# A change to a kernel

A Trainium2 kernel in raw Bass. Each change is traced through the code before it is run; then its result is given, and at the end why.

## The inputs

From the reference program:

~~~python
D_MODEL = 1024
BATCH = 1
SEQ = 2048
DEPTH = 1
DEC_BATCH = 8
DEC_SEQ = 1
PAST_LEN = 8192
PAGE_SIZE = 128
HEAD_DIM = 64
D_MIX = D_MODEL
A_HEADS = (D_MIX // 2) // HEAD_DIM
A_KV_HEADS = 1
B_HEADS = (D_MIX - A_HEADS * HEAD_DIM) // HEAD_DIM
B_KV_HEADS = 2
IDX_HEADS = 8
IDX_DIM = 64
TOPK_MAX = 256
ROPE_DIM = HEAD_DIM // 4
IDX_ROPE_DIM = IDX_DIM // 4
ROPE_THETA = 500000.0
N_META = 16
D_FF = ((8 * D_MODEL + 3 * 256 - 1) // (3 * 256)) * 256
Q_BLOCK = 128
LN_EPS = 1e-5
ALPHA = (2.0 * DEPTH) ** 0.25
BETA = (8.0 * DEPTH) ** -0.25
FORGET_BIAS_INIT = 3.0
FORGET_W_SCALE = 0.5
IN_SIZES = (A_HEADS * HEAD_DIM, A_KV_HEADS * HEAD_DIM, A_KV_HEADS * HEAD_DIM,
            IDX_HEADS * IDX_DIM, IDX_DIM, IDX_HEADS,
            B_HEADS * HEAD_DIM, B_KV_HEADS * HEAD_DIM, B_KV_HEADS * HEAD_DIM, B_HEADS)
N_IN = sum(IN_SIZES)
kernel_name = 'hybrid_dsa_fox_decode_step'
~~~

The reference program's inputs, by name, type and shape:

~~~text
x_prompt: float32 [1, 2048, 1024]
x_sample: float32 [8, 1, 1024]
cache_a_kv: float32 [1, 640, 128, 2, 1, 64]
cache_idx_k: float32 [1, 640, 128, 64]
cache_b_kv: float32 [1, 640, 128, 2, 2, 64]
cache_b_logf: float32 [1, 640, 128, 8]
page_table: int32 [8, 64]
meta: float32 [16, 1024]
ln_emb_g: float32 [1024]
ln_emb_b: float32 [1024]
w_in: float32 [1, 1024, 2000]
b_forget: float32 [1, 8]
w_o: float32 [1, 1024, 1024]
ln1_g: float32 [1, 1024]
ln1_b: float32 [1, 1024]
w_gate: float32 [1, 1024, 2816]
w_up: float32 [1, 1024, 2816]
w_down: float32 [1, 2816, 1024]
ln2_g: float32 [1, 1024]
ln2_b: float32 [1, 1024]
~~~

## The kernel

This version passes the check below. Parts that the changes do not touch are left out, as marked.

~~~python
from contextlib import ExitStack
import numpy as np
import concourse.bass as bass
from concourse import mybir
F32 = mybir.dt.float32
F32R = mybir.dt.float32r
I32 = mybir.dt.int32
ALU = mybir.AluOpType
ACT = mybir.ActivationFunctionType
AX = mybir.AxisListType
ds = bass.ds
P = 128
D = 1024
KD = D // P
N_META, SEQ, N_SAMPLE = 16, 2048, 8
TOTAL = N_META + SEQ
ALL = TOTAL + N_SAMPLE
TILES = -(-ALL // P)
ROWS = TILES * P
HD = 64
HEADS = 8
PAST, PAGE = 8192, 128
PAGES = PAST // PAGE
TOPK = 256
ROPE = 16
# ... lines 26 to 35 left out
def wait_alone(eng, semaphore, value):
    eng.wait_ge(semaphore, value)
# ... lines 38 to 41 left out
        self.eng, self.sem, self.n, self.base = eng, sem, 0, 0
# ... lines 43 to 45 left out
    def wait(self):
        self.eng.wait_ge(self.sem, self.base + self.n)
# ... lines 48 to 64 left out
def project(nc, X, RT, W_IN, LN_G, LN_B, BF, CONST, PN, QTA, QTB, KTD, HN, keep):
    ident, ones = keep["ident"], keep["ones"]
    with ExitStack() as ctx:
        def sb(name, shape, dt=F32):
            return ctx.enter_context(nc.sbuf_tensor(name, shape, dt))
        def sem(name):
            return ctx.enter_context(nc.semaphore(name))
# ... lines 72 to 145 left out
        block = ctx.enter_context(nc.Block())
        @block.sync
        def _(sp):
# ... lines 149 to 154 left out
            def load(t, p, i):
# ... lines 156 to 158 left out
                sp.dma_start(x_in[p][:], X[ds(t * P, P), :]).then_inc(x_here[p], 16)
                sp.dma_start(rt[p][:], RT[ds(t * P, P), :]).then_inc(x_here[p], 16)
# ... lines 161 to 165 left out
        def _(pool):
# ... lines 167 to 173 left out
            def stage(t, p, i):
                wait_alone(pool, h_done, t + 1)
                pool.dma_start(HN[ds(t * P, P), :], x_in[p][:]).then_inc(h_stored[p], 16)
                wait_alone(pool, lf_done, t + 1)
                pool.dma_start(PN[ds(t * P, P), :], pn[p][:]).then_inc(pn_stored[p], 16)
# ... lines 179 to 188 left out
            def store_q(t):
                wait_alone(pool, q_evac, 5 * (t + 1))
                pool.dma_start(QTA[ds(t * P, P), :], qaiT[:].rearrange("p a b c -> p (a b c)")).then_inc(q_stored, 16)
                pool.dma_start(QTB[ds(t * AUG, AUG), :], qbT[:].rearrange("p a b c -> p (a b c)")).then_inc(q_stored, 16)
                m, at = (N_META, 0) if is_first(t) else (P, t * P - (P - N_META))
                pool.dma_start(KTD[0:2, :, ds(at, m)].rearrange("a p n -> p a n"), kT[:, 0:2, 0:m]).then_inc(k_stored, 16)
                pool.dma_start(KTD[2:4, 0:AUG, ds(at, m)].rearrange("a p n -> p a n"), kT[0:AUG, 2:4, 0:m]).then_inc(k_stored, 16)
# ... lines 196 to 263 left out
        def _(act):
            def tile(t, p, i):
# ... lines 266 to 271 left out
                for j in range(PROJ_CHUNKS):
                    act.wait_ge(proj_ps, t * PROJ_CHUNKS + j + 1)
                    act.activation(pn[p][:, j * PROJ_W:(j + 1) * PROJ_W], pP[:, j, 0:PROJ_W], ACT.Copy).then_inc(pn_done, 1)
# ... lines 275 to 279 left out
                act.activation(sp_e[:], az[:], ACT.Exp, scale=-1.0).then_inc(act_own, 1)
# ... lines 281 to 285 left out
            def copy_h(t, p):
# ... lines 287 to 289 left out
                act.activation(hT[p][:].rearrange("p a b -> p (a b)"), pT[:].rearrange("p a b -> p (a b)"),
                               ACT.Copy).then_inc(hT_done, 1)
            def copy_q(t):
                if not is_first(t):
                    act.wait_ge(q_stored, 32 * t)
                for b in (0, 1, 3, 4):
# ... lines 296 to 299 left out
                    act.activation(out.rearrange("p a b -> p (a b)"), pQ[0:rows, b % 2, :], ACT.Copy).then_inc(q_evac, 1)
# ... lines 301 to 307 left out
        def _(v):
            ch = Chain(v, dve)
            def norm(t, p, turn):
                v.wait_ge(x_here[p], 32 * (turn + 1))
# ... lines 312 to 382 left out
BITS = 32
def count_at_least(v, out, x, cand, cnt):
    return v.tensor_scalar(out, x, cand.bitcast(F32), 0.0, ALU.is_ge, ALU.add, accum_out=cnt)
# ... lines 386 to 398 left out
    yield v.tensor_scalar(ties, x, least, 0.0, ALU.is_gt, ALU.add, accum_out=cnt)
# ... lines 400 to 406 left out
SPAN = 1024
TURNED = 4
class Tally:
    def __init__(self, first=0):
        self.n, self.base, self.outer = first, 0, []
    def at(self, more=0):
        return self.base + (self.n + more)
    def add(self, k=1):
        self.n += k
    def enter(self, turn, per):
        self.outer.append((self.n, self.base))
        self.base = self.base + turn * per
# ... lines 419 to 422 left out
def wait(eng, semaphore, value):
    if not isinstance(value, int) or value > 0:
        wait_alone(eng, semaphore, value)
def spans(width):
    parts = -(-width // SPAN)
    each = -(-width // (16 * parts)) * 16
    return [(c, min(each, width - c)) for c in range(0, width, each)]
QT = SEQ // P
def width(t):
    return (t + 1) * P + N_META
def attend(nc, PN, QTA, QTB, KTD, MASK, MT, keep):
    ident = keep["ident"]
    LATE = 32
    with ExitStack() as ctx:
        def sb(name, shape, dt=F32):
            return ctx.enter_context(nc.sbuf_tensor("at_" + name, shape, dt))
        def sem(name):
            return ctx.enter_context(nc.semaphore(name))
        ka_high = sb("ka_high", [P, TOTAL], F32R)
        ka_low = sb("ka_low", [P, TOTAL], F32R)
        ki_high = sb("ki_high", [P, TOTAL], F32R)
        ki_low = sb("ki_low", [P, TOTAL], F32R)
        kbT = sb("kbT", [P, 2, TOTAL])
        va = sb("va", [P, QT + 1, HD])
        vb = sb("vb", [P, QT + 1, 2 * HD])
        q_raw = sb("q_raw", [P, HEADS, P])
        q_a = sb("q_a", [P, HEADS, P], F32R)
        q_i = sb("q_i", [P, HEADS, P], F32R)
        qbT = sb("queries_b", [AUG, 2, 4, P])
        wi = [sb(f"wi{p}", [P, HEADS]) for p in range(2)]
        mask = sb("mask", [P, TOTAL])
        scores = [sb(f"scores{p}", [P, TOTAL]) for p in range(2)]
        cand = sb("cand", [P, 1], I32)
# ... lines 456 to 462 stand in the diff
        den = sb("den", [P, 2 * HEADS])
        rden = sb("rden", [P, 2 * HEADS])
        rsum = sb("rsum", [P, 2, P])
        mixT = sb("mixT", [P, 8, P])
        S = [ctx.enter_context(nc.psum_tensor(f"S{b}", [P, SPAN], F32)) for b in range(2)]
        tr = [ctx.enter_context(nc.psum_tensor(f"tr{b}", [P, 4, P], F32)) for b in range(2)]
        pv = [ctx.enter_context(nc.psum_tensor(f"pv{b}", [P, 2, P], F32)) for b in range(2)]
        kb_here = [sem(f"kb_here{part}") for part in range(2)]
        k_here = [sem(f"k_here{step}") for step in range(4)]
        k_split = sem("k_split")
        v_here = [sem(f"v_here{part}") for part in range(2)]
        raw_here = sem("raw_here")
        q_split = sem("q_split")
        qb_here = sem("qb_here")
        wi_here = sem("wi_here")
# ... lines 478 to 483 stand in the diff
        exp_done = sem("exp_done")
        tr_full = sem("tr_full")
        tr_copied = sem("tr_copied")
        pv_step = sem("pv_step")
        norm_step = sem("norm_step")
        rden_done = sem("rden_done")
        mix_stored = sem("mix_stored")
        COUNTS = ("full", "relu", "acc", "topk", "ttr", "exp", "tr", "pvs", "norm")
        FIRST_TOPK = TOPK // P - 1
# ... lines 493 to 495 left out
        def units(t):
            return len(spans(width(t)))
        def weighed(t, g):
            t, g = t + g // 4, g % 4
            return 4 * sum(range(2, t + 2)) + (g + 1) * (t + 2)
        def turned(t, g):
            return weighed(t, g) + max(0, 4 * t + g + 1)
        def has_next_scores(t):
# ... lines 504 to 513 stand in the diff
            return mask[:, TOTAL - width(t):TOTAL]
        def load_keys(queue, to, k, signal, first, last):
            rows = to.shape[0]
            queue.dma_start(to[:, first:last], KTD[k, 0:rows, first:last]).then_inc(signal, 16)
        block = ctx.enter_context(nc.Block())
        @block.sync
        def _(sp):
            def load_raw(t, a):
# ... lines 522 to 528 stand in the diff
            def load_wi(t, p):
                sp.dma_start(wi[p][:], PN[ds((t + 1) * P, P), WI:WI + HEADS]).then_inc(wi_here, 16)
            def store_mix(t):
# ... lines 532 to 559 stand in the diff
                    sp.dma_start(to[N_META:P, 0], PN[P:2 * P - N_META, c]).then_inc(v_here[0], 16)
                    sp.dma_start(to[:, 1], PN[2 * P - N_META:3 * P - N_META, c]).then_inc(v_here[0], 16)
            for t in range(QT):
                tile(t)
            wait(sp, norm_step, 4 * QT)
            store_mix(QT - 1)
            sp.wait_ge(mix_stored, 16 * QT)
        @block.gpsimd
        def _(pool):
            def split(q, turn):
                wait(pool, raw_here, turn * 64 + 64)
                pool.tensor_copy(q[:], q_raw[:]).then_inc(q_split, 1)
# ... lines 572 to 578 stand in the diff
                pool.tensor_copy(high[:, cols], low[:, cols].bitcast(F32)).then_inc(k_split, 1)
                pool.wait_ge(k_split, 2 * step + 1)
                pool.tensor_tensor(low[:, cols], low[:, cols].bitcast(F32), high[:, cols].bitcast(F32), ALU.subtract).then_inc(k_split, 1)
# ... lines 582 to 589 stand in the diff
                    pool.dma_start(to[0:N_META, QT], PN[P + SEQ - N_META:P + SEQ, c]).then_inc(v_here[1], 16)
            pool.dma_start(mask[:, 0:TOTAL - near], MASK[:, 0:TOTAL - near]).then_inc(mask_here[1], 16)
            for g in range(2):
# ... lines 593 to 619 stand in the diff
                        ins = pe.matmul(out[:, lo:lo + w], lhsT, rhs, start=(k == 0), stop=(k == len(passes) - 1))
# ... lines 621 to 627 stand in the diff
                                    for lo in range(0, w, 512)])
            def split_products(kind, q, high, low, W, n):
                for c, w in spans(W):
                    unit(kind, n, [(lo, min(512, w - lo), [(q, keys[:, c + lo:c + min(w, lo + 512)]) for keys in (high, low)])
                                   for lo in range(0, w, 512)])
            def turn(n, of):
                wait(pe, tr_copied, n["tr"].at(-state["ends"]))
                for h in range(4):
                    ins = pe.transpose(tr[state["tb"] % 2][:, h, :], of(h), ident[:])
                ins.then_inc(tr_full, 1)
                n["tr"].add()
                state["ends"] = 1
                state["tb"] += 1
            def turn_sums_and_late(n, slot, late):
                wait(pe, tr_copied, n["tr"].at(-1))
                for c in range(2):
                    for e in range(2):
                        h = slot + 2 * c + e
                        ins = pe.matmul(tr[state["tb"] % 2][e * HD:(e + 1) * HD, c, :], rden[:, h:h + 1].to_broadcast([P, HD]),
                                        ident[:], start=True, stop=True)
                ins.then_inc(tr_full, 1)
                for h in range(4):
                    ins = pe.matmul(tr[state["tb"] % 2][0:N_META, 2, h * LATE:(h + 1) * LATE], late(h), ident[:, P - LATE:P],
# ... lines 651 to 653 left out
                state["ends"] = 2
                state["tb"] += 1
            def weigh(blocks, W, n, values):
                nb = W // P
                grp, bank = state["group"] % 2, state["group"] % 2
                for two in pairs(blocks):
                    if two[0] == 0:
# ... lines 661 to 663 left out
                        if state["group"] == 0 or state["group"] == 4:
                            wait(pe, v_here[state["group"] // 4], 16 * (6, 4)[state["group"] // 4])
                    ready = state["turned"]
                    for kb in two:
                        turn(n, lambda h: probs[:, grp, h, kb * P:(kb + 1) * P])
                        state["turned"] = state["turned"] + [(kb, n["tr"].at(), state["block"] % TURNED)]
                        state["block"] += 1
                    over = two[-1] == nb - 1
                    if over:
                        wait(pe, rden_done, state["group"] + 1)
                        slot = 4 * (state["group"] % 4)
                        turn_sums_and_late(n, slot, lambda h: probs[:, grp, h, nb * P:nb * P + N_META])
                        ready = state["turned"]
                    for done, copied, at in ready:
                        wait(pe, tr_copied, copied)
                        turned_probs = pT[:, at, :].rearrange("p (c e n) -> p e c n", e=2, n=P)
                        for e in range(2):
                            ins = pe.matmul(pv[bank][e * HD:(e + 1) * HD], values(done, P), turned_probs[:, e],
                                            start=(done == 0), stop=False)
                        ins.then_inc(pv_step, 1)
                    state["turned"] = state["turned"][len(ready):]
                    if over:
                        wait(pe, tr_copied, n["tr"].at(-1))
                        late_probs = pT[0:N_META, state["block"] % TURNED, 0:4 * LATE].rearrange("p (c e n) -> p e c n", e=2, n=LATE)
                        for e in range(2):
                            ins = pe.matmul(pv[bank][e * HD:(e + 1) * HD, :, P - LATE:P], values(nb, N_META), late_probs[:, e],
                                            start=False, stop=True)
                        ins.then_inc(pv_step, 1)
                        state["block"] += 1
                        n["norm"].add(1)
# ... lines 694 to 705 stand in the diff
                if t == 0 or t == 2:
# ... lines 707 to 716 stand in the diff
                        else:
                            split_products("ttr", q_a[:, 4 * (g - 2) + h, :], ka_high, ka_low, W, n)
                        if g > 0:
# ... lines 720 to 727 stand in the diff
        @block.scalar
        def _(act):
            state = dict(group=0, tb=0)
            n = {k: Tally() for k in COUNTS}
            def softmax(W, n, h):
                k = len(spans(W))
                n["ttr"].add(k)
                n["full"].add(k)
                wait(act, ttr_done, n["ttr"].at())
                slot = 4 * (state["group"] % 4) + h
                row = probs[:, state["group"] % 2, h, 0:W]
                act.activation(row, row, ACT.Exp, bias=nmax[:, slot:slot + 1], scale=-1.0,
                               accum_out=den[:, slot:slot + 1]).then_inc(exp_done, 1)
                n["exp"].add()
                if h == 3:
                    state["group"] += 1
            def copies(blocks, nb, n):
                for kb in blocks:
# ... lines 746 to 748 left out
                    act.activation(pT[:, n["pvs"].n % TURNED, :], tr[state["tb"] % 2][:].rearrange("p a b -> p (a b)"), ACT.Copy)\
                        .then_inc(tr_copied, 1)
                    n["pvs"].add()
                    state["tb"] += 1
                    if kb == nb - 1:
                        n["tr"].add(2)
                        wait(act, tr_full, n["tr"].at())
                        wait(act, pv_step, n["pvs"].at(1 - TURNED))
                        act.activation(pT[0:N_META, n["pvs"].n % TURNED, 0:4 * LATE], tr[state["tb"] % 2][0:N_META, 2, :], ACT.Copy)\
                            .then_inc(tr_copied, 1)
                        n["pvs"].add()
                        wait(act, norm_step, n["norm"].at())
# ... lines 761 to 792 stand in the diff
        @block.vector
        def _(v):
            state = dict(group=0, out=0)
            n = {k: Tally() for k in COUNTS}
            def logits(W, n, bias, h, read):
                grp = state["group"] % 2
                if h == 0:
                    wait(v, tr_full, read)
                slot = 4 * (state["group"] % 4) + h
                for k, (c, w) in enumerate(spans(W)):
                    b = n["full"].n % 2
                    n["full"].add()
                    wait(v, s_full, n["full"].at())
                    if k:
                        wait(v, ttr_done, n["ttr"].at())
                    v.tensor_tensor_reduce(probs[:, grp, h, c:c + w], S[b][:, 0:w], bias[:, c:c + w], -HD ** -0.5,
                                           nmax[:, slot:slot + 1] if k else 3.4e38, ALU.add, ALU.min,
                                           nmax[:, slot:slot + 1]).then_inc(ttr_done, 1)
                    n["ttr"].add()
                if h == 3:
                    state["group"] += 1
            def invert_sums(k):
                wait(v, exp_done, 4 * (k + 1))
                slots = slice(4 * (k % 4), 4 * (k % 4) + 4)
                v.reciprocal(rden[:, slots], den[:, slots]).then_inc(rden_done, 1)
            def normalise(first, n, t, g):
                wait(v, pv_step, weighed(t, g))
                wait(v, tr_copied, turned(t, g))
                o = pv[state["out"] % 2]
# ... lines 822 to 844 stand in the diff
                wait(v, topk_step, n["topk"].at())
            def search(t, steps):
                W = width(t)
                for step in steps:
                    if step == 0:
                        chained(n, v.memset(cand[:], 0))
                    chained(n, count_at_least(v, ties[:, 0:W], scores[t % 2][:, 0:W], cand[:], count[:]))
                    chained(n, judge(v, step, count[:], miss[:]))
                    chained(n, next_candidate(v, step, miss[:], cand[:]))
            def steps_beside(t, g, h):
# ... lines 855 to 870 stand in the diff
                        bias = scores[t % 2]
                        for ins in choose(v, bias[:, 0:W], ties[:, 0:W], cand[:], count[:], NEG):
# ... lines 873 to 880 stand in the diff
                            invert_sums(4 * t + g - 1)
                        if h == 2 and (t > 0 or g >= 2):
                            if g == 2 and t > 0:
# ... lines 884 to 891 stand in the diff
            for g in range(2):
                normalise(2 * g, n, QT - 1, 2 + g)
GROUPS = 5
GCOLS = -(-(SEQ + N_SAMPLE) // (2 * GROUPS)) * 2
FF_COLS = GROUPS * GCOLS
FC = D_FF // P
BLOCKS = -(-GCOLS // P)
def mix_out(nc, MT, HN, W_O, LN_G, LN_B, H1T, keep):
    ident = keep["ident"]
    with ExitStack() as ctx:
        def sb(name, shape, dt=F32):
            return ctx.enter_context(nc.sbuf_tensor(name, shape, dt))
        def sem(name):
            return ctx.enter_context(nc.semaphore(name))
# ... lines 906 to 932 left out
        def run(eng, body):
# ... lines 934 to 944 left out
        block = ctx.enter_context(nc.Block())
        @block.sync
        def _(sp):
# ... lines 948 to 951 left out
            def tile(t, p, i, ln):
# ... lines 953 to 955 left out
                sp.dma_start(mixT[p][:].rearrange("p a b -> p (a b)"), MT[ds(t * P, P), :]).then_inc(in_here[p], 16)
                sp.dma_start(hn[p][:], HN[ds(t * P, P), :]).then_inc(in_here[p], 16)
            run(sp, tile)
        @block.gpsimd
        def _(pool):
            pool.memset(eps[:], EPS).then_inc(eps_set, 1)
            def tile(t, p, i, ln):
                wait_alone(pool, t_copied, t + 1)
                to = H1T.rearrange("(k p) n -> p k n", p=P)
                if isinstance(t, int) and t == 0:
                    pool.dma_start(to[:, :, SEQ:FF_COLS], h1T[p][:, :, N_META:N_META + FF_COLS - SEQ]).then_inc(stored[p], 16)
                else:
                    pool.dma_start(to[:, :, ds(t * P - P, P)], h1T[p][:]).then_inc(stored[p], 16)
# ... lines 969 to 972 left out
        def _(pe):
            def turn(t, p):
# ... lines 975 to 995 left out
        def _(act):
            def copy(t, p, i):
# ... lines 998 to 1000 left out
                act.activation(h1T[p][:].rearrange("p a b -> p (a b)"), pt[p][:], ACT.Copy).then_inc(t_copied, 1)
# ... lines 1002 to 1010 left out
        def _(v):
            def tile(t, p, i, ln):
# ... lines 1013 to 1016 left out
                for j in range(2):
                    c = slice(j * 512, (j + 1) * 512)
                    v.scalar_tensor_tensor(out=z[p][:, c], in0=hn[p][:, c], scalar=ALPHA, in1=po[p][:, c],
                                           op0=ALU.mult, op1=ALU.add).then_inc(z_done, 1)
# ... lines 1021 to 1029 left out
                v.tensor_scalar(z[p][:], z[p][:], mv[:, 0:1], rs[:], ALU.subtract, ALU.mult).then_inc(ln_step, 1)
                v.wait_ge(ln_step, ln.at(4))
                v.tensor_tensor(z[p][:], z[p][:], g1[:], ALU.mult).then_inc(ln_step, 1)
# ... lines 1033 to 1036 left out
def feed_forward(nc, H1T, W_GATE, W_UP, W_DOWN, LN_G, LN_B, Y, keep):
    ident = keep["ident"]
    with ExitStack() as ctx:
        def sb(name, shape, dt=F32):
            return ctx.enter_context(nc.sbuf_tensor("ff_" + name, shape, dt))
        def sem(name):
            return ctx.enter_context(nc.semaphore("ff_" + name))
# ... lines 1044 to 1086 left out
        def run(eng, start, hidden, down, rows, ahead):
# ... lines 1088 to 1103 left out
            def block(g, r, half):
# ... lines 1105 to 1124 left out
        block = ctx.enter_context(nc.Block())
        @block.sync
        def _(sp):
# ... lines 1128 to 1137 left out
            def hidden(g, f, p, n, cols_next):
                wait_alone(sp, w_low_done, n["w"].at(-1))
                for m, src in enumerate((W_GATE, W_UP)):
                    to = w_raw[p][:, m * KD * P:(m + 1) * KD * P].rearrange("p (k n) -> p k n", n=P)
                    sp.dma_start(to, src.rearrange("(k p) n -> p k n", p=P)[:, :, ds(f * P, P)]).then_inc(w_here[p], 16)
            def down(g, d, p, n, cols_next):
                wait_alone(sp, w_low_done, n["w"].at(-1))
                for m in range(2):
                    part = slice(m * FC // 2, (m + 1) * FC // 2)
                    sp.dma_start(w_raw[p][:].rearrange("p (f n) -> p f n", n=P)[:, part],
                                 W_DOWN.rearrange("(f p) n -> p f n", p=P)[:, part, ds(d * P, P)]).then_inc(w_here[p], 16)
# ... lines 1149 to 1199 left out
        def _(act):
            def split(p, n, more, cols):
                act.wait_ge(w_here[p], (n["w"].at(more - AHEAD["w"]) - p) * 16 + 32)
                act.wait_ge(products, n["w"].at(more - 1))
                act.activation(w_high[p][:, 0:cols], w_raw[p][:, 0:cols], ACT.Copy).then_inc(w_high_done, 1)
            def split_h(g):
                act.wait_ge(h_here, g * 16 + 16)
                act.activation(h_high[:], zT[g % 2][:], ACT.Copy).then_inc(h_high_done, 1)
# ... lines 1208 to 1214 left out
            def hidden(g, f, p, n, cols_next):
# ... lines 1216 to 1220 left out
                act.activation(hid_high[:, ds(f, 1), :].squeeze(1), silu[:, p], ACT.Copy).then_inc(hid_high_done, 1)
# ... lines 1222 to 1235 left out
        def _(v):
            def split(p, n, more, cols):
                v.wait_ge(w_high_done, n["w"].at(more + 1))
                v.tensor_tensor(w_low[p][:, 0:cols], w_raw[p][:, 0:cols], w_high[p][:, 0:cols].bitcast(F32),
                                ALU.subtract).then_inc(w_low_done, 1)
# ... lines 1241 to 1249 left out
            def hidden(g, f, p, n, cols_next):
# ... lines 1251 to 1253 left out
                v.tensor_tensor(silu[:, p], silu[:, p], ps[p][:, 1, 0:GCOLS], ALU.mult).then_inc(hid_done, 1)
# ... lines 1255 to 1257 left out
            def down(g, d, p, n, cols_next):
# ... lines 1259 to 1261 left out
                v.scalar_tensor_tensor(out=zT[g % 2][:, ds(d, 1), :].squeeze(1), in0=zT[g % 2][:, ds(d, 1), :].squeeze(1), scalar=ALPHA,
                                       in1=ps[p][:, 0, 0:GCOLS], op0=ALU.mult, op1=ALU.add).then_inc(z_done, 1)
            def rows(g, r, half, m, n):
# ... lines 1265 to 1279 left out
                v.tensor_scalar(out, x, mv[0:m, 0:1], rs[0:m], ALU.subtract, ALU.mult).then_inc(ln_step, 1)
                v.wait_ge(ln_step, ln(4))
                v.tensor_tensor(out, out, g2[0:m], ALU.mult).then_inc(ln_step, 1)
                v.wait_ge(ln_step, ln(5))
                v.tensor_tensor(out, out, b2[0:m], ALU.add).then_inc(y_done, 1)
            for semaphore, first in ((w_low_done, "w"), (hid_done, "hid"), (hid_low_done, "hid"), (z_done, "z"), (y_done, "y")):
                v.sem_inc(semaphore, AHEAD[first])
            v.wait_ge(consts, 32)
            run(v, start, hidden, down, rows, ahead)
NB = N_SAMPLE
# ... lines 1290 to 1292 left out
SPLIT_W = PAST // SPLIT + 1
# ... lines 1294 to 1296 left out
SLOTS = 3
def decode(nc, PN, PAGES, CACHE_A, CACHE_I, CACHE_B, CACHE_LF, CONST, PMOD, EXPAND, OWN, SEQS, SC, MT, keep):
    ident, ones = keep["ident"], keep["ones"]
    with ExitStack() as ctx:
        def sb(name, shape, dt=F32):
            return ctx.enter_context(nc.sbuf_tensor("de_" + name, shape, dt))
        def sem(name):
            return ctx.enter_context(nc.semaphore("de_" + name))
        after = sb("after", [P, P])
        same = sb("same", [P, P])
# ... lines 1307 to 1314 left out
        q_i = sb("q_i", [P, NB, HEADS])
        q_a = sb("q_a", [HD, NB, HEADS])
# ... lines 1317 to 1322 left out
        scores = work[0:NB]
        spread = sb("spread", [P, SPLIT_W])
        chosen = sb("chosen", [P, SPLIT_W])
        ties = sb("ties", [P, SPLIT_W])
# ... lines 1327 to 1337 left out
        relu = sb("relu", [P, 2, 2, 512])
# ... lines 1339 to 1359 left out
        S = ctx.enter_context(nc.psum_tensor("de_S", [P, 4, 512], F32))
# ... lines 1361 to 1395 left out
        topk_step = sem("topk_step")
        total_ps = sem("total_ps")
        moved = sem("moved")
        last = sem("last")
# ... lines 1400 to 1407 left out
        def kind(n):
# ... lines 1409 to 1415 left out
        def slots(n):
            first = SLOTS * (n - 1)
# ... lines 1418 to 1422 left out
        block = ctx.enter_context(nc.Block())
        @block.sync
        def _(sp):
# ... lines 1426 to 1434 left out
            sp.dma_start(SC, scores).then_inc(moved, 16)
            sp.wait_ge(moved, 16)
            sp.dma_start(spread[:], SC.rearrange("b (c n) -> (b c) n", n=SPLIT_W)).then_inc(moved, 16)
            sp.wait_ge(topk_step, 3 * BITS + 8)
            sp.dma_start(SC.rearrange("b (c n) -> (b c) n", n=SPLIT_W), chosen[:]).then_inc(moved, 16)
            sp.wait_ge(moved, 48)
            sp.dma_start(scores, SC).then_inc(moved, 16)
# ... lines 1442 to 1446 left out
        def _(pool):
# ... lines 1448 to 1450 left out
            def gather(to, rows, at, signal):
                pool.indirect_dma_start(to, None, rows, bass.IndirectOffsetOnAxis(ap=at, axis=0)).then_inc(signal, 16)
# ... lines 1453 to 1474 left out
        def _(pe):
            def turn(unit, count, of, rows=P):
# ... lines 1477 to 1517 left out
            def products_i(G):
# ... lines 1519 to 1522 left out
                for j in range(4):
                    for g in range(2):
                        half = slice(g * HD, (g + 1) * HD)
# ... lines 1526 to 1544 left out
            def add_up(k):
                pe.wait_ge(topk_step, counted(k))
                pe.matmul(total, (sooner if k == BITS + 1 else same)[:], count[:], start=True, stop=True).then_inc(total_ps, 1)
# ... lines 1548 to 1638 left out
            pe.wait_ge(last, 6)
# ... lines 1640 to 1644 left out
        def _(act):
            def copy_keys(unit, slot, rows):
                act.wait_ge(tr_full, unit + 1)
                act.activation(kT[0:rows, slot, :], tr[0:rows, unit % 2, :], ACT.Copy).then_inc(tr_copied, 1)
# ... lines 1649 to 1652 left out
            act.activation(q_i[:], heads(0, P), ACT.Copy).then_inc(new_copied, 1)
            act.activation(q_b[:], heads(64, P), ACT.Copy, scale=HD ** -0.5).then_inc(new_copied, 1)
            act.activation(q_a[:], heads(128, HD), ACT.Copy, scale=HD ** -0.5).then_inc(new_copied, 1)
            act.activation(kn_i[:], tr[0:HD, 0, 192:200], ACT.Copy).then_inc(new_copied, 1)
            act.activation(kn_a[:], tr[0:HD, 0, 200:208], ACT.Copy).then_inc(new_copied, 1)
            act.activation(kn_b[:], tr[:, 0, 208:216], ACT.Copy).then_inc(new_copied, 1)
            for u in range(2):
                act.activation(w_sel[:, u, 4 * u:4 * u + 4], tr[:, 0, 216 + 4 * u:220 + 4 * u], ACT.Copy).then_inc(new_copied, 1)
# ... lines 1661 to 1663 left out
            act.activation(relu_new[:], new_ps[:, 0:2], ACT.Relu, scale=HD ** -0.5 * HEADS ** -0.5).then_inc(relu_new_done, 1)
# ... lines 1665 to 1689 left out
            def copy_p(n):
                if n >= 2:
                    act.wait_ge(pv_done, n - 1)
                for u in range(2):
                    unit = unit_p(n, u)
                    act.wait_ge(tr_full, unit + 1)
                    act.activation(pT[:, n % 2, u], tr[:, unit % 2, :].rearrange("p (r j h) -> p r j h", r=4, j=4)[:, :, :, 0:HEADS],
                                   ACT.Copy).then_inc(tr_copied, 1)
# ... lines 1698 to 1707 left out
            for x in range(6):
                act.wait_ge(last_ps, 3 if x < 3 else 6)
                g, u = (None, x) if x < 2 else divmod(x - 2, 2)
                first, count_h, c0 = (0, HEADS, 0) if g is None else (4 * g, 4, 4 + 2 * g)
# ... lines 1712 to 1718 left out
        def _(v):
            v.memset(S[:], 0.0).then_inc(cleared, 1)
            v.memset(pw[:], 0.0).then_inc(cleared, 1)
            v.wait_ge(const_here, 8 * 16)
            for k, (at, n, units) in enumerate(((0, 16, PAGE // RUN_B), (NB * 16, 8, PAGE // RUN_A), (NB * 24, 4, PAGE // RUN_I))):
                cols = slice(at, at + NB * n)
                v.tensor_scalar(runs[:, cols], pages[:, cols], float(units), pmod[:, k:k + 1], ALU.mult, ALU.add).then_inc(runs_done, 1)
# ... lines 1726 to 1731 left out
            v.tensor_tensor(st_w[:, :, 0:HEADS], new[:, WI:WI + HEADS].unsqueeze(1).to_broadcast([NB, 4, HEADS]),
                            own[:].unsqueeze(2).to_broadcast([NB, 4, HEADS]), ALU.mult).then_inc(staged, 1)
            v.tensor_tensor(lf_later[0:NB].rearrange("p (b h) -> p b h", b=NB),
                            new[:, FL:FL + HEADS].unsqueeze(1).to_broadcast([NB, NB, HEADS]),
                            ident[0:NB, 0:NB].unsqueeze(2).to_broadcast([NB, NB, HEADS]), ALU.mult).then_inc(staged, 1)
            v.memset(work[:], 0.0).then_inc(cleared, 1)
            v.wait_ge(cleared, 3)
            v.memset(scores, NEG).then_inc(cleared, 1)
# ... lines 1740 to 1749 left out
            v.tensor_copy(scores[:, NEW:NEW + 1], new_ps[0:NB, 6:7]).then_inc(i_scored, 1)
            for G in range(1, GROUPS_I, 2):
                c, hf, _ = of_group(G)
                v.wait_ge(i_w, G + 1)
                to = scores[:, 4 * c * SPLIT_W:(4 * c + 4) * SPLIT_W].rearrange("b (c n) -> b c n", n=SPLIT_W)[:, :, 0:SPLIT_W - 1]
                to = to.rearrange("b c (p r g) -> b c p r g", r=8, g=2)
# ... lines 1756 to 1791 left out
            def peak(n):
# ... lines 1793 to 1798 left out
                v.reduce_max(m_now[:], S[:, 2 * (n % 2):2 * (n % 2) + 2, :], AX.X).then_inc(m_step, 1)
# ... lines 1800 to 1807 left out
                v.tensor_scalar(neg_m[:], m_now[:], -1.0, None, ALU.mult).then_inc(m_step, 1)
                v.wait_ge(m_step, 4 * n + 4)
                v.tensor_copy(m_old[k][:], m_now[:]).then_inc(m_done, 1)
            def update(n):
                k, w = kind(n), P if kind(n) == "b" else HD
                done = (min(n + 1, 15) if n < 16 else 15) + 2 * n
                v.wait_ge(exp_done, n + 1)
                v.tensor_tensor(den[k][:], den[k][:], shrink[:], ALU.mult).then_inc(upd, 1)
                v.wait_ge(upd, done + 1)
                v.tensor_tensor(den[k][:], den[k][:], den_now[:], ALU.add).then_inc(upd, 1)
                v.wait_ge(upd, done + 2)
# ... lines 1819 to 1826 left out
            def counts(k):
                if k < BITS:
                    if k == 0:
                        v.wait_ge(moved, 32)
                        v.memset(cand[:], 0).then_inc(topk_step, 1)
                    v.wait_ge(topk_step, 3 * k + 1)
                    count_at_least(v, chosen[:], spread[:], cand[:], count[:]).then_inc(topk_step, 1)
# ... lines 1834 to 1839 left out
            def decide(k):
# ... lines 1841 to 1847 left out
                else:
                    done = 3 * BITS + 4
# ... lines 1850 to 1890 left out
def build_program(nc, a, o):
# ... lines 1892 to 1894 left out
    QTA = scratch("QTA", [ROWS, 8 * P])
# ... lines 1896 to 1912 left out
def shape_constants():
# ... lines 1914 to 1917 left out
    half = ROPE // 2
# ... lines 1919 to 1926 left out
    same = seq[:, None] == seq[None, :]
# ... lines 1928 to 1971 left out
~~~

## The check

Each version is built for the chip and then run in the instruction-level simulator with its race detector on. The run must end, and the outputs must be finite and agree with the reference within bounds. A version can fail by a data race, a semaphore race, a deadlock, NaN or inf, wrong values, a read of memory that it has not written, or a refusal by the build. The simulator fills memory that was never written with NaN and refuses most reads of bytes that still belong to an earlier tile.

## Change 1, to the kernel above

~~~diff
--- before.py
+++ after.py
@@ -456,7 +456,7 @@
         miss = sb("miss", [P, 1], I32)
         count = sb("count", [P, 1])
         relu = sb("relu", [P, 2, SPAN + 16])
-        ties = relu[:].rearrange("p a b -> p (a b)")
+        ties = sb("ties", [P, TOTAL])
         probs = sb("probs", [P, 2, 4, TOTAL])
         nmax = sb("nmax", [P, 2 * HEADS])
         pT = sb("pT_sb", [P, TURNED, 4 * P])
@@ -478,6 +478,7 @@
         mask_here = [sem(f"mask_here{part}") for part in range(2)]
         s_full = sem("s_full")
         relu_done = sem("relu_done")
+        weighted = sem("weighted")
         acc_done = sem("acc_done")
         topk_step = sem("topk_step")
         ttr_done = sem("ttr_done")
@@ -504,10 +505,14 @@
             return FIRST_TOPK <= t + 1 < QT
         def searched(t):
             return (3 * BITS + 1 + CHOOSE_STEPS) * max(0, t + 1 - FIRST_TOPK) + (t >= FIRST_TOPK)
+        def index_units(t):
+            return HEADS * units(t + 1) if has_next_scores(t) else 0
         def before(t):
             b = sum(units(u) for u in range(t))
-            i = sum(HEADS * units(u + 1) for u in range(t) if has_next_scores(u))
+            i = sum(index_units(u) for u in range(t))
             return dict(full=16 * b + i, ttr=16 * b, acc=i)
+        def splits(t, a):
+            return 2 * (2 * t - 1) if not a else 2 * (2 * t + 2 if t < QT - 1 else 2 * t + 1)
         def share(nb, j, parts):
             return range(nb * j // parts, nb * (j + 1) // parts)
         def mask_of(t):
@@ -522,7 +527,7 @@
                 for half in range(2):
                     for e in range(2):
                         to = q_raw[half * HD:(half + 1) * HD].rearrange("p (c e) n -> p e c n", e=2)[:, e]
-                        sp.dma_start(to, QTA[ds((t + 1) * P + e * HD, HD), a * 512:(a + 1) * 512].rearrange("p (c n) -> p c n", c=4))\
+                        sp.dma_start(to, QTA[ds((t + 1) * P + e * HD, HD), (1 - a) * 512:(2 - a) * 512].rearrange("p (c n) -> p c n", c=4))\
                             .then_inc(raw_here, 16)
             def load_b(t):
                 sp.dma_start(qbT[:].rearrange("p a b c -> p (a b c)"), QTB[ds((t + 1) * AUG, AUG), :]).then_inc(qb_here, 16)
@@ -532,28 +537,31 @@
                 sp.dma_start(MT[ds((t + 1) * P, P), :], mixT[:].rearrange("p a b -> p (a b)")).then_inc(mix_stored, 16)
             def tile(t):
                 now = before(t)
+                if t + 2 < QT:
+                    wait(sp, q_split, splits(t, 1))
+                    load_raw(t + 2, 0)
+                    wait(sp, acc_done, now["acc"])
+                    load_wi(t + 2, t % 2)
                 if t + 1 < QT:
-                    wait(sp, q_split, t * 4 + 2)
+                    wait(sp, q_split, splits(t + 2, 0) if t + 2 < QT else splits(t, 1))
                     load_raw(t + 1, 1)
-                    wait(sp, acc_done, now["acc"])
-                    load_wi(t + 1, (t + 1) % 2)
-                    wait(sp, q_split, t * 4 + 4)
-                    load_raw(t + 1, 0)
                 if t > 0:
                     wait(sp, norm_step, 4 * t)
                     store_mix(t - 1)
                 if t + 1 < QT:
-                    wait(sp, s_full, now["full"] + 8 * units(t))
+                    wait(sp, s_full, now["full"] + 8 * units(t) + index_units(t))
                     load_b(t + 1)
             near = width(1)
             load_b(0)
             for g in range(2):
                 load_keys(sp, kbT[0:AUG, g], 2 + g, kb_here[0], 0, near)
+            load_raw(1, 0)
             sp.dma_start(mask[:, TOTAL - near:TOTAL], MASK[:, TOTAL - near:TOTAL]).then_inc(mask_here[0], 16)
-            load_raw(0, 0)
-            for k, to in enumerate((ka_low, ki_low)):
-                load_keys(sp, to[:].bitcast(F32), k, k_here[k], 0, near)
-            load_wi(0, 0)
+            for k, to in ((1, ki_low), (0, ka_low)):
+                load_keys(sp, to[:].bitcast(F32), k, k_here[1 - k], 0, near)
+            load_wi(1, 1)
+            wait(sp, q_split, 2)
+            load_raw(0, 1)
             with nc.allow_non_contiguous_dma(reason="rows of 256 and 512 bytes"):
                 for to, c in ((va, slice(VA, VA + HD)), (vb, slice(VB, VB + P))):
                     sp.dma_start(to[0:N_META, 0], PN[0:N_META, c]).then_inc(v_here[0], 16)
@@ -572,7 +580,25 @@
                 wait(pool, q_split, turn * 2 + 1)
                 low = slice(HD, P)
                 pool.tensor_tensor(q[low], q_raw[low], q[low].bitcast(F32), ALU.subtract).then_inc(q_split, 1)
-            split(q_a, 0)
+            def sum_scores(t):
+                done = before(t - 1)
+                if t >= FIRST_TOPK + 2:
+                    wait(pool, ttr_done, done["ttr"])
+                if t == FIRST_TOPK:
+                    wait(pool, mask_here[0], 16)
+                elif t == FIRST_TOPK + 1:
+                    wait(pool, mask_here[1], 16)
+                wait(pool, q_split, splits(t - 1, 1))
+                k = done["acc"]
+                for h in range(HEADS):
+                    for c, w in spans(width(t)):
+                        k += 1
+                        wait(pool, weighted, k)
+                        if k > 1:
+                            wait(pool, acc_done, k - 1)
+                        pool.tensor_tensor(scores[t % 2][:, c:c + w], relu[:, (k - 1) % 2, 0:w],
+                                           (scores[t % 2] if h else mask_of(t))[:, c:c + w], ALU.add).then_inc(acc_done, 1)
+            split(q_i, 0)
             def split_keys(step, k, cols):
                 high, low = ((ka_high, ka_low), (ki_high, ki_low))[k]
                 pool.wait_ge(k_here[step], 16)
@@ -582,8 +608,9 @@
                 pool.wait_ge(k_split, 2 * step + 2)
             near = width(1)
             pool.wait_ge(q_split, 2)
-            for k in range(2):
-                split_keys(k, k, slice(0, near))
+            for k in (1, 0):
+                split_keys(1 - k, k, slice(0, near))
+            split(q_a, 1)
             with nc.allow_non_contiguous_dma(reason="rows of 256 and 512 bytes"):
                 for to, c in ((va, slice(VA, VA + HD)), (vb, slice(VB, VB + P))):
                     pool.dma_start(to[:, 2:QT], PN[3 * P - N_META:P + SEQ - N_META, c].rearrange("(k p) n -> p k n", p=P)).then_inc(v_here[1], 16)
@@ -593,27 +620,30 @@
                 load_keys(pool, kbT[0:AUG, g], 2 + g, kb_here[1], near, TOTAL)
             for k, to in ((1, ki_low), (0, ka_low)):
                 load_keys(pool, to[:].bitcast(F32), k, k_here[3 - k], near, TOTAL)
-            for t in range(QT - 1):
-                if t == 1:
-                    pool.wait_ge(q_split, 6)
+            for t in range(QT):
+                if has_next_scores(t):
+                    sum_scores(t + 1)
+                if t == 0:
+                    wait(pool, q_split, 4)
                     for step, k in ((2, 1), (3, 0)):
                         split_keys(step, k, slice(near, TOTAL))
-                wait(pool, s_full, before(t)["full"])
-                split(q_i, t * 2 + 1)
-                wait(pool, s_full, before(t + 1)["full"])
-                split(q_a, t * 2 + 2)
+                turn = 2 * t + 2
+                if t + 2 < QT:
+                    wait(pool, s_full, before(t)["full"] + 8 * units(t) + index_units(t))
+                    split(q_i, turn)
+                    turn += 1
+                if t + 1 < QT:
+                    wait(pool, s_full, before(t + 1)["full"])
+                    split(q_a, turn)
         @block.tensor
         def _(pe):
-            state = dict(kind="ttr", run=0, group=0, tb=0, block=0, turned=[], ends=1)
+            state = dict(last=[], group=0, tb=0, block=0, turned=[], ends=1)
             n = {k: Tally() for k in COUNTS}
             def unit(kind, n, matmuls):
-                if state["kind"] != kind:
-                    state["before"], state["kind"], state["run"] = state["kind"], kind, 0
                 sems = {"ttr": ttr_done, "relu": relu_done}
-                if state["run"] < 2 and "before" in state:
-                    wait(pe, sems[state["before"]], n[state["before"]].at(state["run"] - 1))
-                else:
-                    wait(pe, sems[kind], n[kind].at(-1))
+                if len(state["last"]) == 2:
+                    other, value = state["last"][0]
+                    wait(pe, sems[other], value)
                 out = S[n["full"].n % 2]
                 for lo, w, passes in matmuls:
                     for k, (lhsT, rhs) in enumerate(passes):
@@ -621,7 +651,7 @@
                 ins.then_inc(s_full, 1)
                 n["full"].add()
                 n[kind].add()
-                state["run"] += 1
+                state["last"] = [*state["last"][-1:], (kind, n[kind].at())]
             def logits_b(g, h, W, n):
                 for c, w in spans(W):
                     unit("ttr", n, [(lo, min(512, w - lo), [(qbT[:, g, h, :], kbT[0:AUG, g, c + lo:c + min(w, lo + 512)])])
@@ -694,12 +724,12 @@
                         state["group"] += 1
             def values(g):
                 return (lambda kb, keys: vb[0:keys, kb, g * HD:(g + 1) * HD]) if g < 2 else (lambda kb, keys: va[0:keys, kb, :])
-            def indexer(t):
+            def indexer(t, h):
                 if has_next_scores(t):
-                    wait(pe, q_split, t * 4 + 4)
-                    wait(pe, k_split, 4 if t < 1 else (6 if t < 2 else 8))
-                    for h in range(HEADS):
-                        split_products("relu", q_i[:, h, :], ki_high, ki_low, width(t + 1), n)
+                    if h == 0:
+                        wait(pe, q_split, splits(t + 1, 0))
+                        wait(pe, k_split, 2 if t < 1 else 6)
+                    split_products("relu", q_i[:, h, :], ki_high, ki_low, width(t + 1), n)
             def tile(t):
                 W = width(t)
                 wait(pe, qb_here, t * 16 + 16)
@@ -707,10 +737,8 @@
                     wait(pe, kb_here[t // 2], 32)
                 for g in range(4):
                     if g == 2:
-                        if t >= FIRST_TOPK:
-                            indexer(t)
-                        wait(pe, q_split, t * 4 + 2)
-                        wait(pe, k_split, 2 if t < 2 else 8)
+                        wait(pe, q_split, splits(t, 1))
+                        wait(pe, k_split, 4 if t < 2 else 8)
                     for h in range(4):
                         if g < 2:
                             logits_b(g, h, W, n)
@@ -720,8 +748,8 @@
                             weigh(share(t + 1, h, 4), W, n, values(g - 1))
                         elif t > 0:
                             weigh(share(t, h, 4), width(t - 1), n, values(3))
-                if t < FIRST_TOPK:
-                    indexer(t)
+                        if g < 2:
+                            indexer(t, 4 * g + h)
             for t in range(QT):
                 tile(t)
             weigh(range(QT), width(QT - 1), n, values(3))
@@ -761,32 +789,32 @@
                         act.activation(rsum[:], tr[state["tb"] % 2][:, 0:2], ACT.Copy).then_inc(tr_copied, 1)
                         n["norm"].add(1)
                         state["tb"] += 1
-            def relus(W, n):
+            def relus(t, h, W, n):
                 for c, w in spans(W):
-                    b = n["full"].n % 2
+                    s, b = n["full"].n % 2, n["relu"].n % 2
                     n["full"].add()
                     wait(act, s_full, n["full"].at())
                     wait(act, acc_done, n["acc"].at(-1))
-                    act.activation(relu[:, b, 0:w], S[b][:, 0:w], ACT.Relu, scale=HD ** -0.5 * HEADS ** -0.5).then_inc(relu_done, 1)
+                    act.activation(relu[:, b, 0:w], S[s][:, 0:w], ACT.Relu, scale=HD ** -0.5 * HEADS ** -0.5).then_inc(relu_done, 1)
                     n["relu"].add()
+                    wait(act, relu_done, n["relu"].at())
+                    act.activation(relu[:, b, 0:w], relu[:, b, 0:w], ACT.Copy, scale=wi[t % 2][:, h:h + 1]).then_inc(weighted, 1)
                     n["acc"].add()
-            def indexer(t):
+            def indexer(t, h):
                 if has_next_scores(t):
-                    wait(act, topk_step, searched(t))
-                    for h in range(HEADS):
-                        relus(width(t + 1), n)
+                    if h == 0:
+                        wait(act, wi_here, 16 * (t + 1))
+                    relus(t + 1, h, width(t + 1), n)
             def tile(t):
                 for g in range(4):
-                    if g == 2 and t >= FIRST_TOPK:
-                        indexer(t)
                     for h in range(4):
                         if g > 0:
                             copies(share(t + 1, h, 4), t + 1, n)
                         elif t > 0:
                             copies(share(t, h, 4), t, n)
                         softmax(width(t), n, h)
-                if t < FIRST_TOPK:
-                    indexer(t)
+                        if g < 2:
+                            indexer(t, 4 * g + h)
             for t in range(QT):
                 tile(t)
             copies(range(QT), QT, n)
@@ -822,23 +850,6 @@
                 v.tensor_tensor(mixT[:, first:first + 2, :], o[:], rsum[:], ALU.mult).then_inc(norm_step, 1)
                 n["norm"].add()
                 state["out"] += 1
-            def index_scores(t):
-                if t == FIRST_TOPK + 1:
-                    wait(v, mask_here[1], 16)
-                wait(v, wi_here, t * 16 + 16)
-                for h in range(HEADS):
-                    for c, w in spans(width(t)):
-                        b = n["full"].n % 2
-                        n["full"].add()
-                        n["relu"].add()
-                        wait(v, relu_done, n["relu"].at())
-                        if h:
-                            wait(v, acc_done, n["acc"].at(1 - units(t)))
-                        v.scalar_tensor_tensor(out=scores[t % 2][:, c:c + w], in0=relu[:, b, 0:w], scalar=wi[t % 2][:, h:h + 1],
-                                               in1=(scores[t % 2] if h else mask_of(t))[:, c:c + w], op0=ALU.mult, op1=ALU.add)\
-                            .then_inc(acc_done, 1)
-                        n["acc"].add()
-                wait(v, acc_done, n["acc"].at())
             def chained(n, ins):
                 ins.then_inc(topk_step, 1)
                 n["topk"].add()
@@ -855,16 +866,13 @@
                 half = BITS // 2
                 if g >= 2:
                     first = (4 * (g - 2) + h) * half // 8
-                    return t + 1, range(first, first + half // 8) if FIRST_TOPK < t + 1 < QT else ()
-                if t == FIRST_TOPK:
-                    first = (4 * g + h) * BITS // 8
-                    return t, range(first, first + BITS // 8)
+                    return t + 1, range(first, first + half // 8) if has_next_scores(t) else ()
                 first = half + (4 * g + h) * half // 8
-                return t, range(first, first + half // 8) if t > FIRST_TOPK else ()
+                return t, range(first, first + half // 8) if t >= FIRST_TOPK else ()
             def tile(t):
                 W = width(t)
-                if t == 0:
-                    wait(v, mask_here[0], 16)
+                if t == 0 or t == 2:
+                    wait(v, mask_here[t // 2], 16)
                 bias = mask_of(t)
                 for g in range(4):
                     if g == 2 and t >= FIRST_TOPK:
@@ -873,8 +881,8 @@
                             chained(n, ins)
                         if t == FIRST_TOPK:
                             chained(n, v.tensor_tensor(bias[:, 0:W], bias[:, 0:W], mask_of(t), ALU.min))
-                        if has_next_scores(t):
-                            index_scores(t + 1)
+                    if g == 2:
+                        wait(v, acc_done, before(t + 1)["acc"])
                     for h in range(4):
                         search(*steps_beside(t, g, h))
                         if h == 1 and t + g > 0:
@@ -884,8 +892,8 @@
                                 wait(v, mix_stored, t * 16)
                             normalise((0, 2, 4, 6)[g], n, t, g - 2)
                         logits(W, n, bias, h, turned(t, g - 2) if t > 0 or g >= 2 else 0)
-                if t < FIRST_TOPK and has_next_scores(t):
-                    index_scores(t + 1)
+                        if g < 2 and has_next_scores(t):
+                            n["full"].add(units(t + 1))
             for t in range(QT):
                 tile(t)
             invert_sums(4 * QT - 1)
~~~

### Trace

1. The hunks in order:
   - `ties` becomes its own SBUF tensor, and semaphore `weighted` is new.
   - `index_units`, `splits` and a rewritten `before` are count helpers.
   - `load_raw` swaps the column halves of QTA.
   - Sync `tile` loads index queries and `wi` two tiles ahead (`raw_here`, `wi_here`). The prologue is reordered, with `k_here[1 - k]`.
   - Pool gains `sum_scores` and a new split order (`q_split`, `k_split`).
   - PE `unit` keeps its last two signals. `indexer(t, h)` is interleaved at g < 2.
   - ACT weights `relu` in place from `wi`.
   - DVE loses `index_scores`. Search halves and mask waits change, and `full` is advanced at g < 2.

2. Space. `ties` adds 2064*4 = 8256 bytes. The printed attend tensors are:
   - keys 33024, kbT 16512, va and vb 13056
   - q_raw, q_a and q_i 12288, qbT 4096, wi 64
   - mask and scores 24768, relu 8320, ties 8256, probs 66048
   - pT 8192, rsum 1024, mixT 4096, and about 204 of small ones

   The total is 199948, against the 208 KiB = 212992 that the Trainium skill's SBUF page leaves on trn2. About 13 KB remain for `ident`, `ones` and padding, so it fits.

3. Split counts. Each split adds 2. Pool order is q_i for tile 1 (turn 0), q_a for tile 0 (turn 1), then at loop t q_i for tile t+2 and q_a for tile t+1. `splits(1,0)` = 2, `splits(0,1)` = 4, `splits(2,0)` = 6 and `splits(1,1)` = 8 all match. At the end, q_i for tile 15 is turn 28, giving 58 = `splits(15,0)`. q_a for tile 15 is turn 30, giving 62 = `splits(15,1)`. Sync loads in the same order, and each load first waits for the preceding split. With `(1 - a)`, a = 0 takes columns 512:1024, which were the q_i columns before. `q_raw` and `raw_here` hold.

4. Keys. Step 0 is now ki near and step 1 is ka near. The indexer at t = 0 waits for 2 and later for 6. q_a products wait for 4 at t < 2 and then 8. The far steps 2 and 3 are ki and ka with `k_here[3 - k]`. Every read follows its split.

5. Are S banks released properly? `state["last"][0]` is the unit two back, which used the same S. Its kind picks `ttr_done` or `relu_done`, with the count recorded after that unit. PE, ACT and DVE all take logits first and then index units for g < 2. DVE skips `units(t + 1)` to stay aligned. The two S tensors are separate, so alternation is covered.

6. Relu slots. Zero-based unit k uses slot k % 2 after `acc_done` >= k-1, so unit k-2 has been summed. The in-place Copy waits for `relu_done` of its own unit, and Pool waits for `weighted`. Pool numbers k from 1 and reads (k-1) % 2, the same slot. At t = 15, spans are 3 of 688, within 1040. `ACT.Copy` with a `[P, 1]` scale from `wi`: the skill's ScalarE page allows a per-partition pointer scale, though it does not single out Copy. Pool's operands are all SBUF.

7. Scores. `sum_scores(t)` starts at `before(t-1)["acc"]`, the end of tile t-1's sums. Each add waits for its predecessor. For t = 3 it waits for `before(2)["ttr"]`, so tile 1's readers of scores[1] are done. Tile 1 uses mask part 0 only; tile 2 waits for part 1 too. DVE at g == 2 waits for `before(t + 1)["acc"]` before searching tile t+1. Tile 1's first 16 bits now run in tile 0 at g >= 2, and the remaining 16 in tile 1. No bit is skipped. `ties` no longer shares bytes with `relu`, so dropping ACT's `topk_step` wait exposes nothing.

8. Can the new loop lock? Pool at t needs weighted units from tile t at g < 2. Those need q_i already split at t-1 (turn 0 for t = 0). q_i for t+2 then needs `s_full` at mid tile. Sync needs that split before `load_raw(t + 1, 1)` and `store_mix(t - 1)`. PE reaches mid tile without `mix_stored`, and the 4t norms finish in tile t at g = 1. At t = 14 sync waits for `splits(14,1)` = 60, already given. No cycle appears.

9. `wi`: are the bytes safe? `load_wi(t + 2, t % 2)` follows `acc_done` >= `before(t)["acc"]`. Tile t's weighting has then finished reading that buffer, so the overwrite is ordered.

10. `wi_here`: does the count name one transfer? The prologue issues `load_wi(1, 1)`, raising it by 16. In `tile(0)`, sync does `wait(sp, q_split, splits(0, 1))` = 4, then `load_raw(2, 0)`, then `wait(sp, acc_done, 0)`, which is no wait, then `load_wi(2, 0)`, another 16 on the same semaphore. ACT's `indexer(0, 0)` does `wait(act, wi_here, 16)`. Does q_split 4 prove the first wi load landed? It proves that raw loads for tiles 1 and 0 landed; their semaphore is `raw_here`. Pool never waits for `wi_here`. Being earlier on sync's queue does not help: the Trainium skill's DMA page says completion is not FIFO per issuing engine. It warns that two DMAs in flight on one semaphore can fill each other's count. So 16 may be made of increments from both transfers, with wi[1] incomplete.

11. Later trips. At t = 1, `load_wi(3, 1)` waits for `acc_done` >= 8, proving wi for tile 1 landed, while ACT's wait for 32 concerns tile 2's load. Sync's q_split wait is for 8, the q_a of tile 1, which Pool makes before its sums of tile 2. Load 2 may still be open while load 3 is issued. Middle trip t = 7: ACT waits for 128 for tile 8, while load 9 can already be adding. At t = 14, ACT wants 240 and load 15 is the last, so that wait alone is full.

12. Is this new? Before, DVE's first wait was for tile 1 at 32, the total of loads 0 and 1. Load 2 was held by `acc_done` for tile 1, which follows that wait. Every earlier wait took the full outstanding sum. The two-ahead prefetch breaks that.

13. Weighing: slots, banks, counts and progress close. The open fault is `wi_here`, met at ACT's first index wait in tile 0, where increments of load 1 and load 2 are unordered. The data race on wi[1] is its consequence, so the semaphore race ranks first. Forecast: the race detector reports a semaphore race on `wi_here`. The remaining doubt is whether it treats transfers on one queue as ordered.

Verdict before the run: it fails with a semaphore race (chance of passing: 24 in 100).

### Result

The version passed the check. It also gave the right result on a Trainium2 chip.

## Why change 1 passed

A near version failed with a data race:

~~~text
RaceCondition: Serialization hazard (Pool instruction with Q7 core 0 reading SBUF partitions 64-79 then Pool instruction with Q7 core 4 reading SBUF partitions 64-79): the earlier instruction is Pool instruction #229 and engine Pool is only synchronized with Pool instructions through #228 when the current instruction issues; two Q7 cores both reading, or both writing, the same 16 SBUF partitions at the same time can corrupt data and hang the Pool engine (seen on trn2 hardware). Make the Pool engine wait for the earlier instruction's completion before it issues the current one.
Earlier instruction:
[cut]
~~~

From that version to this one:

~~~diff
--- before.py
+++ after.py
@@ -589,4 +589,5 @@
                 elif t == FIRST_TOPK + 1:
                     wait(pool, mask_here[1], 16)
+                wait(pool, q_split, splits(t - 1, 1))
                 k = done["acc"]
                 for h in range(HEADS):
@@ -742,5 +743,4 @@
                         if g < 2:
                             logits_b(g, h, W, n)
-                            indexer(t, 4 * g + h)
                         else:
                             split_products("ttr", q_a[:, 4 * (g - 2) + h, :], ka_high, ka_low, W, n)
@@ -749,4 +749,6 @@
                         elif t > 0:
                             weigh(share(t, h, 4), width(t - 1), n, values(3))
+                        if g < 2:
+                            indexer(t, 4 * g + h)
             for t in range(QT):
                 tile(t)
~~~

The weak place is Pool's step from `split` to `sum_scores`. The second half of a split uses `low = slice(HD, P)`, so its operands start at partition 64 and Q7 core 0 reads 64-79. The adds in `sum_scores` start at partition 0, so core 4 reads 64-79. The message states the rule: Pool must wait for the earlier instruction's completion before issuing the next.

`wait(pool, q_split, splits(t - 1, 1))` does this. The last split before `sum_scores(1)` brings `q_split` to 4, before `sum_scores(2)` to 8, and before `sum_scores(15)` to 60. The wait asks for exactly 4, 8 and 60.

The near version lacks that line. Its message has core 0 and then core 4 on 64-79, likely the subtract of `split(q_a, ...)` and the first add. `weighted` does not cover the pair: in tile 0 it needs only the q_i split, count 2.

`wi_here` also holds. `load_wi(2, 0)` follows `q_split` 4, hence full `raw_here` from `load_raw(0, 1)`, issued after `load_wi(1, 1)`. All these loads have outer dimensions of 64 or 128, so k = 16. By the DMA page, each engine's increment lands only after its earlier writes.

The trace in hindsight. Step 10 went wrong: "Being earlier on sync's queue does not help". It used the page's general warning without working out k or following `raw_here`. The page's counterexample is a later k = 1 DMA; here the raw and `wi` loads all use 16 engines, and strongly ordered increments carry the order. In later tiles `load_raw(t + 1, 1)` is issued after `load_wi(t + 2, t % 2)`, and the next `wi` load waits for the q_a split that consumed it. Step 11's "Load 2 may still be open", step 12's claim that prefetch breaks the order, and step 13's race all fall with it.

The decisive place was not visited. Step 3 counted splits and step 7 followed the adds, but neither compared `q[low]`, starting at 64, with adds starting at 0, nor mentioned the new wait in `sum_scores`. Comparing the start partitions of neighbouring Pool instructions would have shown why it is needed.

To carry over. When compute moves onto Pool beside an instruction whose operands start at another partition, check for a wait on the earlier one's completion. Before calling a shared DMA semaphore racy, work out k for each transfer and look for a later full-count wait on the same queue and engines.
